# A change to a kernel

A Trainium2 kernel in raw Bass for eight cores. Each change is traced through the code before it is run; then its result is given, and at the end why.

## The inputs

From the reference program:

~~~python
D_MODEL = 1024
BATCH = 2
SEQ = 8192
DEPTH = 1
HEAD_DIM = 128
ATT_HEADS = 4
DILATED_PAIRS = ((128, 1), (512, 4), (2048, 16))
N_DIL_GROUPS = len(DILATED_PAIRS)
Q_W = N_DIL_GROUPS * ATT_HEADS * HEAD_DIM
KV_W = ATT_HEADS * HEAD_DIM
POOL_WINDOWS = (2, 4, 8, 16)
N_POOL_GROUPS = len(POOL_WINDOWS)
POOL_GROUP_DIM = 128
POOL_W = N_POOL_GROUPS * POOL_GROUP_DIM
MIX_W = KV_W + POOL_W
IN_W = Q_W + 2 * KV_W + POOL_W
BLOCK = 128
ROT_DIM = HEAD_DIM // 4
ROT_HALF = ROT_DIM // 2
ROPE_THETA = 500000.0
N_MEM = 256
X_HEADS = 4
X_W = X_HEADS * HEAD_DIM
D_FF = ((8 * D_MODEL // 3 + 255) // 256) * 256
EPS = 1e-6
NEG_INF = -1e30
kernel_name = "hybrid_pool_dilated_attn_block"
def setup_inputs(seed: int = 0) -> dict:
    key = jax.random.key(seed)
    ks = jax.random.split(key, 24)
    f32 = jnp.float32
    def w(k, shape, fan_in):
        return jax.random.normal(k, shape, f32) * (fan_in ** -0.5)
    def gain(k, shape):
        return 1.0 + 0.02 * jax.random.normal(k, shape, f32)
    x = jax.random.normal(ks[0], (BATCH, SEQ, D_MODEL), f32)
    mem = jax.random.normal(ks[1], (BATCH, N_MEM, D_MODEL), f32)
    offset = jax.random.randint(ks[2], (BATCH, 1), 0, 4096, dtype=jnp.int32)
    positions = jnp.arange(SEQ, dtype=jnp.int32)[None, :] + offset
    return {
        "x": x,
        "mem": mem,
        "positions": positions,
        "mix_norm_g": gain(ks[3], (DEPTH, D_MODEL)),
        "w_in": w(ks[4], (DEPTH, D_MODEL, IN_W), D_MODEL),
        "q_norm_g": gain(ks[5], (DEPTH, HEAD_DIM)),
        "k_norm_g": gain(ks[6], (DEPTH, HEAD_DIM)),
        "pool_w": w(ks[7], (DEPTH, N_POOL_GROUPS, POOL_GROUP_DIM, POOL_GROUP_DIM), POOL_GROUP_DIM),
        "pool_scale": gain(ks[8], (DEPTH, POOL_W)),
        "w_out": w(ks[9], (DEPTH, MIX_W, D_MODEL), MIX_W),
        "cross_norm_g": gain(ks[10], (DEPTH, D_MODEL)),
        "mem_norm_g": gain(ks[11], (DEPTH, D_MODEL)),
        "w_cq": w(ks[12], (DEPTH, D_MODEL, X_W), D_MODEL),
        "w_ckv": w(ks[13], (DEPTH, D_MODEL, 2 * X_W), D_MODEL),
        "cq_norm_g": gain(ks[14], (DEPTH, HEAD_DIM)),
        "ck_norm_g": gain(ks[15], (DEPTH, HEAD_DIM)),
        "w_co": w(ks[16], (DEPTH, X_W, D_MODEL), X_W),
        "ffn_norm_g": gain(ks[17], (DEPTH, D_MODEL)),
        "w_gate_up": w(ks[18], (DEPTH, D_MODEL, 2 * D_FF), D_MODEL),
        "w_down": w(ks[19], (DEPTH, D_FF, D_MODEL), D_FF),
    }
~~~

## The kernel

This version passes the check below. Parts that the changes do not touch are left out, as marked.

~~~python
import contextlib
import numpy as np
import concourse.bass as bass
import concourse.mybir as mybir
from concourse.bass_utils import run_bass_kernel_spmd
F32 = mybir.dt.float32
BF16 = mybir.dt.bfloat16
I32 = mybir.dt.int32
AF = mybir.ActivationFunctionType
ALU = mybir.AluOpType
N_CORES = 8
TOK = 2048
HALO = 2048
D = 1024
DFF = 2816
PI = float(np.pi)
ARENA_BYTES = 207 * 1024
KB = 1024
C_CROSS, C_MEM, C_FFN, C_CQ, C_CK, C_MIX = 0, 8, 16, 24, 25, 26
C_CQS, C_EPS = 34, 35
C_QG, C_KG = 36, 37
NCOL = 38
SC = float(128.0 ** -0.5)
EPSV = 1e-6
DBG = {}
def numbered(keys):
    return {k: i + 1 for i, k in enumerate(keys)}
UNITS = [(_T, "k") for _T in range(4)] + [(_T, "v") for _T in range(4)]
for _T in range(4, 32):
    if _T < 16:
        UNITS += [(_T, "k"), (_T, "v")]
    else:
        UNITS += [(_T, "v"), (_T, "q0"), (_T, "q1"), (_T, "q2"), (_T, "k")]
        if _T == 16:
            UNITS += [(15, "u"), (16, "u")]
        elif _T < 28:
            UNITS += [(_T, "u")]
        elif _T == 31:
            UNITS += [(t, "u") for t in range(28, 32)]
NU = len(UNITS)
UNIT = numbered(UNITS)
QK = numbered([u for u in UNITS if u[1] not in "uv"])
UU = numbered([u for u in UNITS if u[1] == "u"])
EARLY = UNITS.index((16, "v"))
def unit_bank(s):
    return s % 5 if s < EARLY else (2, 3, 4, 0, 1, 5)[(s - EARLY) % 6]
def bank_before(s):
    return max((r for r in range(s) if unit_bank(r) == unit_bank(s)), default=None)
PAIRS = []
W_SCALED = {8: 4, 9: 5, 10: 6, 11: 7, 12: 8, 13: 9, 14: 10, 15: 11}
for _T in range(32):
    PAIRS += [(_T, ("k",))] if _T < 16 else [(_T, ("q0", "q1")), (_T, ("q2", "k"))]
PAIR = numbered(PAIRS)
PAIR_OF = {(T, ws[-1]): (T, ws) for T, ws in PAIRS}
SLOTS = NU + 5
X_LOADS = [(0, 1), (1, 1), (2, 2)] + [(4 * b, 4) for b in range(1, 5)] + [(T, 2) for T in range(20, 32, 2)]
X_OF = {T0 + t: i for i, (T0, n) in enumerate(X_LOADS) for t in range(n)}
W_ORDER = [0, 1, 3, 4, 5, 2]
W_COL = {"k": 0, "v": 1, "u": 2, "q0": 3, "q1": 4, "q2": 5}
ATT = [(h, r4, g) for h in range(4) for r4 in range(4) for g in (2, 1, 0)]
NA = len(ATT)
LAG = 2
SLOTS_B = 18
def out_units(k):
    return [("o", 2 + k // 4, 2 * (k % 4)), ("o", 2 + k // 4, 2 * (k % 4) + 1)] if k < 8 else []
def cross_units(k):
    n = 2 * (k - 6)
    return [("c", n // 8, n % 8), ("c", n // 8, n % 8 + 1)] if 6 <= k < 16 else [("c", 2, oc) for oc in (4, 5, 6, 7)] if k == 16 else []
SUMS = [("o", tb, oc) for tb in range(2) for oc in range(8)]
# ... lines 70 to 73 left out
SUM = numbered(SUMS)
NORMS = ["mem", ("x", 0), ("x", 1), ("x", 2), ("x", 3), ("f", 0), ("f", 1), ("f", 2), ("f", 3)]
NORM = {n: i for i, n in enumerate(NORMS)}
NORM_SLOT = {("x", 1): 1, ("x", 2): 5, ("x", 3): 8, ("f", 0): 11, ("f", 1): 15}
SLOT_NORM = {k: n for n, k in NORM_SLOT.items()}
def norms_before_slot(k):
    return 2 + sum(1 for v in NORM_SLOT.values() if v < k)
def gu_buffer(j):
    return {0: 0, 1: 2}.get(j, 1 - j % 2)
def gu_loads(j):
    return sum(1 for i in range(j + 1) if gu_buffer(i) == gu_buffer(j))
def x_place(T):
    return 4096 * ((T // 4 + 2) % 3) + 1024 * (T % 4) if T < 16 else 2048 * ((T // 2 - 8) % 3) + 1024 * (T % 2)
def turn_bank(p):
    return 5 + p % 2 if p < 16 else 6
def pool_bank(T):
    return {30: 4, 31: 5}.get(T, 7)
def v_buffer(T):
    return T % 8 if T < 16 else T % 4
def v_stores(i, T=32):
    return 16 * sum(1 for t in range(T) if v_buffer(t) == i)
def turned_lag(T):
    return 6 if T < 31 else 5
def last_reader_of_x(T):
    return max(n for (t, _), n in UNIT.items() if t == T)
def scaled_counts(n):
    return (2 * (n + 1), 2 * (n + 1), 0) if n < 4 else (2 * (n + 1), 8 + n - 3, n - 3)
def build_program():
    nc = bass.Bass("TRN2", target_bir_lowering=False)
    dt = lambda name, shape, dtp, kind="ExternalInput": nc.dram_tensor(name, shape, dtp, kind=kind).ap()
# ... lines 104 to 125 left out
    with es:
        arena = es.enter_context(nc.sbuf_tensor("arena", [128, ARENA_BYTES // 4], F32))
        psall = es.enter_context(nc.psum_tensor("psall", [128, 8 * 512], F32))
        psb = [psall[:, i * 512:(i + 1) * 512] for i in range(8)]
        def sem(name):
            return es.enter_context(nc.semaphore(name))
        def view(off, nelem, dtp):
            sz = 2 if dtp == BF16 else 4
            assert off % 32 == 0, off
            nb = nelem * sz
            assert nb % 4 == 0 and off + nb <= ARENA_BYTES, (off, nb)
            v = arena[:, off // 4:(off + nb) // 4]
            if dtp != F32:
                v = v.bitcast(dtp)
            return v
        def ap2(v, p0, npart, col0, dims):
            pstride = v.ap[0][0]
            return bass.AP(v.tensor, v.offset + p0 * pstride + col0, [[pstride, npart]] + [list(d) for d in dims])
# ... lines 144 to 150 left out
        SS = view(6 * KB, 1024, F32)
# ... lines 152 to 154 left out
        SLAB = [28 * KB + h * 20 * KB for h in range(4)]
        KT = [view(SLAB[h], 4096, BF16) for h in range(4)]
        QT = [[view(SLAB[h] + 8 * KB + g * 4 * KB, 2048, BF16) for g in range(3)] for h in range(4)]
# ... lines 158 to 160 left out
        Z = 181 * KB + 256
# ... lines 162 to 184 left out
        VB = [164 * KB, 124 * KB]
# ... lines 186 to 213 left out
        ACTV = [183 * KB + 256 + 2 * f * KB if f < 8 else (124 + 2 * (f - 8)) * KB for f in range(22)]
# ... lines 215 to 219 left out
        outT_v = outT.rearrange("(k p) t -> p k t", p=128)
        def col(i):
            return cols[:, i:i + 1]
        def xs(T, kc):
            return xb[:, x_place(T) + kc * 128:x_place(T) + kc * 128 + 128]
        S0, RR, EP, SQ, RQ = 0, 32, 64, 96, 160
        def st(base, i, n=1):
            return stat[:, base + i:base + i + n]
        def hv(oc, tb):
            return hT[:, tb * 4096 + oc * 512: tb * 4096 + (oc + 1) * 512]
        l_x = [sem(f"l_x{i}") for i in range(len(X_LOADS))]
# ... lines 231 to 248 left out
        s_s0, s_ep, s_rrl, s_rr = [sem("s_" + n) for n in ("s0", "ep", "rrl", "rr")]
        s_sq, s_red, s_rql, s_rq, s_qs, s_rope, s_ropet = [sem("s_" + n) for n in ("sq", "red", "rql", "rq", "qs", "rope", "ropet")]
        s_vst, s_ust, s_dst, s_pooled = [sem("s_" + n) for n in ("vst", "ust", "dst", "pooled")]
# ... lines 252 to 297 left out
        def den_items(pt, g):
            if g == 2:
                return [(ap2(pt, 0, 128, hf * 128, [[256, 4], [1, 128]]), 0, [[1, 512]]) for hf in range(2)]
            if g == 1:
                return [(pt[:, 512:1024], 0, [[64, 2], [128, 4], [1, 64]]), (pt[:, 0:256], 32, [[128, 4], [1, 64]]),
                        (pt[:, 256:512], 0, [[96, 2], [128, 4], [1, 32]])]
            return [(pt[:, 0:512], 0, [[16, 8], [128, 4], [1, 16]]), (pt[:, 512:960], 8, [[16, 7], [128, 4], [1, 16]]),
                    (pt[:, 960:1024], 0, [[120, 2], [128, 4], [1, 8]])]
        GU = [(half, fg, fl, t2) for half in range(2) for fg in range(11)
              for fl, t2 in ([(0, 0), (1, 0), (0, 1), (1, 1)] if fg == 0 else [(0, 0), (0, 1), (1, 0), (1, 1)])]
        DN = [(half, og, ol, t2) for half in range(2) for og in range(4) for ol in range(2) for t2 in range(2)]
        def pe_program(pe):
            def unit(s):
# ... lines 311 to 316 left out
                if back is not None:
                    T5, what5 = UNITS[back]
                    if what5 == "v":
                        pe.wait_ge(s_vst, T5 + 1)
                    elif what5 == "u":
                        pe.wait_ge(s_ust, UU[(T5, what5)])
                    else:
                        pe.wait_ge(s_qs, QK[(T5, what5)])
                pe.wait_ge(l_x[X_OF[T]], 16)
                n0 = 2 * W_ORDER.index(c)
                new = UNITS.index(next(u for u in UNITS if u[1] == what)) == s
# ... lines 328 to 341 left out
            def gram(T):
                pe.wait_ge(l_x[X_OF[T]], 16)
                if T > 0:
                    pe.wait_ge(s_s0, T)
                for kc in range(8):
                    ins = pe.matmul(psb[7][:, 0:128], lhsT=xs(T, kc), rhs=xs(T, kc), start=kc == 0, stop=kc == 7)
                ins.then_inc(s_gram, 1)
# ... lines 349 to 362 left out
            def conv(T):
                first = T == 16
                if first:
                    pe.wait_ge(l_bm, 16)
                    pe.wait_ge(l_edge, 16)
                pe.wait_ge(s_ust, UU[(T, "u")])
                if first:
                    pe.wait_ge(s_s0, 17)
# ... lines 371 to 386 left out
            def pmm(T):
                if T == 16:
                    pe.wait_ge(s_poolw, 1)
                pe.wait_ge(s_dst, T - 15)
                for g in range(4):
                    ins = pe.matmul(psb[pool_bank(T)][:, g * 128:(g + 1) * 128], lhsT=poolw[:, g * 128:(g + 1) * 128],
                                    rhs=dst[T % 2][:, g * 128:(g + 1) * 128], start=True, stop=True)
                ins.then_inc(s_pmm, 1)
            def slot_rest(s):
                for back in (5, 3, 2):
                    if not 0 <= s - back < NU:
                        continue
                    u = UNITS[s - back]
                    if back == 5 and u in PAIR_OF:
                        turn(PAIR[PAIR_OF[u]] - 1)
                    if back == 3 and u[1] == "u" and u[0] >= 16:
                        pmm(u[0])
                    if back == 2 and u[1] == "u" and u[0] >= 16:
                        conv(u[0])
            seen = -1
            for s in range(NU):
                T = max(t for t, _ in UNITS[:s + 1])
# ... lines 409 to 414 left out
            def S_stage(u):
# ... lines 416 to 419 left out
                if u == 0:
                    pe.wait_ge(s_vst, 32)
                    pe.wait_ge(s_qs, len(QK))
                    pe.wait_ge(s_trA, 16)
                    pe.wait_ge(s_trD, 32)
                if u <= 1:
                    pe.wait_ge(s_ust, UU[(29 + 2 * u, "u")])
                for (pc, n, kst, qmv, _, _) in s_items(h, r4, g):
                    b = b0 + pc // 512
# ... lines 429 to 459 left out
            def sum_bank(u):
                x = SUM[u] - 1
                if x < 2:
                    pe.wait_ge(s_exp, NA)
                else:
                    pe.wait_ge(s_sum, x - 1)
                return psb[x % 2]
            def out_unit(tb, oc):
                bank = sum_bank(("o", tb, oc))
                if oc == 0:
                    pe.wait_ge(s_fin, 13 + tb)
                for kc in range(8):
                    if tb == 0 and oc == 0 and kc % 4 == 0:
                        pe.wait_ge(l_wout[kc // 4], 16)
                    src = attnT[:, kc * TOK + tb * 512: kc * TOK + tb * 512 + 512] if kc < 4 else \
                        pooled[:, (kc - 4) * TOK + tb * 512:(kc - 4) * TOK + tb * 512 + 512]
                    ins = pe.matmul(bank, lhsT=wout[:, kc * 1024 + oc * 128: kc * 1024 + oc * 128 + 128], rhs=src,
                                    start=kc == 0, stop=kc == 7)
                ins.then_inc(s_op, 1)
            def cross_out(tb, oc):
                bank = sum_bank(("c", tb, oc))
                if oc == 0:
                    pe.wait_ge(s_oc, 4 * (tb + 1))
                if tb == 0 and oc == 0:
                    pe.wait_ge(l_wco, 16)
                for kc in range(4):
                    ins = pe.matmul(bank, lhsT=wco[:, kc * 1024 + oc * 128: kc * 1024 + oc * 128 + 128],
                                    rhs=oc_[tb % 2][:, kc * 512:(kc + 1) * 512], start=kc == 0, stop=kc == 3)
                ins.then_inc(s_co, 1)
# ... lines 489 to 502 left out
            def mem_key(hh):
                if hh == 0:
                    pe.wait_ge(s_nrm, 8)
                if hh >= 2:
                    pe.wait_ge(s_kc, hh - 1)
                for kc in range(8):
                    if hh == 0 and kc % 4 == 0:
                        pe.wait_ge(l_wckv[kc // 4], 16)
                    ins = pe.matmul(psb[2 + hh % 2][:, 0:256], lhsT=wckv[:, kc * 1024 + hh * 128: kc * 1024 + hh * 128 + 128],
                                    rhs=memn[:, kc * 256:(kc + 1) * 256], start=kc == 0, stop=kc == 7)
                ins.then_inc(s_mk, 1)
            def mem_key_sums(hh):
                if hh >= 1:
                    pe.wait_ge(s_mkl, hh)
                pe.wait_ge(s_mksq, hh + 1)
                pe.matmul(psb[6][:, 0:256], lhsT=ones, rhs=msq[hh % 2], start=True, stop=True).then_inc(s_mkd, 1)
            def mem_value(mt):
                for kc in range(8):
                    ins = pe.matmul(psb[4 + mt], lhsT=memn[:, kc * 256 + mt * 128: kc * 256 + mt * 128 + 128],
                                    rhs=wckv[:, kc * 1024 + 512: kc * 1024 + 1024], start=kc == 0, stop=kc == 7)
                ins.then_inc(s_mv, 1)
# ... lines 524 to 536 left out
            def query_sums(k):
                if k == 0:
                    pe.wait_ge(s_mkl, 4)
                else:
                    pe.wait_ge(s_cql, k)
                pe.wait_ge(s_cqsq, k + 1)
                pe.matmul(psb[6], lhsT=ones, rhs=sqb[k % 2], start=True, stop=True).then_inc(s_cqd, 1)
            def scores(k, mt):
                hh = k % 4
                if k == 0 and mt == 0:
                    pe.wait_ge(s_vc, 1)
                if mt == 0:
                    pe.wait_ge(s_qc, k + 1)
                if 2 * k + mt > 0:
                    pe.wait_ge(s_cp, 2 * k + mt)
                pe.matmul(psb[4], lhsT=kcT[:, hh * 256 + mt * 128: hh * 256 + mt * 128 + 128], rhs=qc[k % 4],
                          start=True, stop=True).then_inc(s_cs, 1)
# ... lines 554 to 658 left out
        def turned_wait(pe, p):
            T, whats = PAIRS[p]
            if T < 16:
                pe.wait_ge(s_trD, p + 1)
            elif whats[0] == "q0":
                pe.wait_ge(s_trD, T + 1)
            else:
                pe.wait_ge(s_trA, T - 15)
        def act_program(act):
# ... lines 668 to 671 left out
            act.activation(out=ap2(SS, 0, 128, 16, ss3), in_=a3, func=AF.Sin)
            act.activation(out=ap2(SS, 0, 128, 0, ss3), in_=a3, func=AF.Sin, scale=-1.0)
            act.wait_ge(s_ang, 2)
            act.activation(out=cosT, in_=ang2, func=AF.Sin).then_inc(s_trig, 1)
            def scale_w(n, ks):
                c, hf = W_ORDER[n // 2], n % 2
                act.wait_ge(l_cols, 16)
                act.wait_ge(l_wst[n % 4], 16 * (n // 4 + 1))
                for k in ks:
                    kc = hf * 4 + k
                    act.activation(out=wch[c][:, kc * 512:(kc + 1) * 512], in_=wst[n % 4][:, k * 512:(k + 1) * 512],
                                   func=AF.Copy, scale=col(C_MIX + kc)).then_inc(s_wA, 1)
            scale_w(0, (1, 3))
            scale_w(1, (1, 3))
            def load_w(n):
                c, hf = W_ORDER[n // 2], n % 2
                nA, nD, nP = scaled_counts(n - 4)
                act.wait_ge(s_wA, nA)
                act.wait_ge(s_wD, nD)
                if nP:
                    act.wait_ge(s_wP, nP)
                act.dma_start(out=wst[n % 4], in_=w_in_d[c, hf]).then_inc(l_wst[n % 4], 16)
            def row_rms(T):
                i = T % 4
                if T >= 4:
                    act.wait_ge(s_vst, T - 3)
                act.wait_ge(s_init, 3)
                if T < 17:
                    act.wait_ge(s_s0, T + 1)
                else:
                    act.wait_ge(s_ms, T - 16)
                act.activation(out=st(RR, i), in_=st(S0, i), func=AF.Ln, bias=col(C_EPS),
                               scale=1.0 if T < 17 else 1.0 / D).then_inc(s_rrl, 1)
                act.wait_ge(s_rrl, T + 1)
                act.activation(out=st(RR, i), in_=st(RR, i), func=AF.Exp, scale=-0.5).then_inc(s_rr, 1)
            def row_square(T):
                i = T % 4
                act.wait_ge(l_row[(T + 1) % 2], 16 * ((T - 17) // 2 + 1))
                act.wait_ge(s_ep, T - 3)
                act.wait_ge(s_rrl, T - 3)
                act.activation(out=xrow[(T + 1) % 2], in_=xrow[(T + 1) % 2], func=AF.Square, accum_out=st(S0, i)).then_inc(s_ms, 1)
            def square(u):
                n = QK[u]
                act.wait_ge(s_unit, UNIT[u])
                if n > 2:
                    act.wait_ge(s_red, n - 2)
                act.activation(out=sqb1[(n - 1) % 2], in_=psb[unit_bank(UNIT[u] - 1)], func=AF.Square).then_inc(s_sq, 1)
            def inverse(p):
                T, whats = PAIRS[p]
                a = st(RQ, (p % 4) * 8, 4 * len(whats))
                act.wait_ge(s_red, QK[(T, whats[-1])])
                act.wait_ge(s_ep, T + 1)
                act.activation(out=a, in_=st(SQ, (p % 4) * 8, 4 * len(whats)), func=AF.Ln, bias=st(EP, T % 4)).then_inc(s_rql, 1)
                act.wait_ge(s_rql, p + 1)
                act.activation(out=a, in_=a, func=AF.Exp, scale=-0.5).then_inc(s_rq, 1)
            def turned(p):
                T, whats = PAIRS[p]
                if T < 16 or whats[0] == "q0":
                    return
                act.wait_ge(s_tr, p + 1)
                pb = psb[6].bitcast(BF16)
                act.activation(out=ap2(QT[0][2], 0, 128, 8 * (T - 16), [[10 * KB, 4], [128, 16], [1, 8]]),
                               in_=ap2(pb, 0, 128, 0, [[128, 4], [1, 16], [16, 8]]), func=AF.Copy, scale=col(C_QG))
                act.activation(out=ap2(KT[0], 0, 128, T * 128, [[10 * KB, 4], [1, 128]]),
                               in_=ap2(pb, 0, 128, 512, [[128, 4], [1, 128]]), func=AF.Copy, scale=col(C_KG)).then_inc(s_trA, 1)
            def evict(u):
                T, what = u
                act.wait_ge(s_unit, UNIT[u])
                act.wait_ge(s_rr, T + 1)
                if what == "v":
                    if T >= 8:
                        act.wait_ge(l_vst[v_buffer(T)], v_stores(v_buffer(T), T))
                    act.activation(out=vst[v_buffer(T)], in_=psb[unit_bank(UNIT[u] - 1)], func=AF.Copy,
                                   scale=st(RR, T % 4)).then_inc(s_vst, 1)
                else:
                    if T >= 18:
                        act.wait_ge(s_conv, min(T - 17, 16))
                    if T < 18:
                        act.wait_ge(l_vst[4 + T % 3], 32)
                    act.activation(out=ust[T % 3], in_=psb[unit_bank(UNIT[u] - 1)], func=AF.Copy,
                                   scale=st(RR, T % 4)).then_inc(s_ust, 1)
            def pool_in(T):
                act.wait_ge(s_conv, T - 15)
                if T >= 18:
                    act.wait_ge(s_pmm, T - 17)
                if T == 16:
                    act.wait_ge(l_vst[7], 32)
                act.activation(out=dst[T % 2], in_=psb[pool_bank(T)], func=AF.Copy).then_inc(s_dst, 1)
            def pool_out(T):
                act.wait_ge(s_pmm, T - 15)
                if T == 16:
                    act.wait_ge(s_poolw, 1)
                    act.wait_ge(s_trig, 1)
                act.activation(out=ap2(pooled, 0, 128, (T - 16) * 8, [[2048, 4], [128, 16], [1, 8]]),
                               in_=ap2(psb[pool_bank(T)], 0, 128, 0, [[128, 4], [8, 16], [1, 8]]), func=AF.Copy).then_inc(s_pooled, 1)
            def unit_at(s):
                return UNITS[s] if 0 <= s < NU else None
            def slot_rest(s):
                u = unit_at(s - 1)
                if u is not None and u[1] in "uv":
                    evict(u)
                elif u is not None:
                    square(u)
                for back in (6, 5):
                    w = unit_at(s - back)
                    if w in PAIR_OF and back == turned_lag(w[0]):
                        turned(PAIR[PAIR_OF[w]] - 1)
                for late, lag in ((0, 4), (1, 3)):
                    w = unit_at(s - lag)
                    if w is not None and w[1] == "u" and w[0] >= 16 and (w[0] >= 28) == bool(late):
                        pool_out(w[0])
                for late, lag in ((0, 3), (1, 2)):
                    w = unit_at(s - lag)
                    if w is not None and w[1] == "u" and w[0] >= 16 and (w[0] >= 28) == bool(late):
                        pool_in(w[0])
                if u in PAIR_OF:
                    inverse(PAIR[PAIR_OF[u]] - 1)
            seen = -1
            for s in range(NU):
                T = max(t for t, _ in UNITS[:s + 1])
                slot_rest(s)
                if T > seen:
                    seen = T
                    row_rms(T)
                if UNITS[s][1] == "q0" and 17 <= T < 31 or UNITS[s] == (16, "u"):
                    row_square(T + 1)
                if UNITS[s] == (3, "k"):
                    scale_w(2, (1, 3))
                    scale_w(3, (1, 3))
                if UNITS[s][1] == "k" and T in (4, 5):
                    load_w(2 * T - 4)
                    load_w(2 * T - 3)
                if UNITS[s][1] == "k" and T in (9, 10, 11, 12):
                    load_w(T - 1)
                if s + 1 < NU and UNITS[s][1] == "v" and T < 16:
                    if T in W_SCALED:
                        scale_w(W_SCALED[T], (0, 2))
            def den_inverse(c):
                if c == 0:
                    act.wait_ge(s_unit, NU)
                if c >= 2:
                    act.wait_ge(s_fin, c - 1)
                act.wait_ge(s_pv, 3 * c + 3)
                act.activation(out=rdt[c % 2], in_=psb[6 + c % 2], func=AF.Ln).then_inc(s_rdl, 1)
                act.wait_ge(s_rdl, c + 1)
                act.activation(out=rdt[c % 2], in_=rdt[c % 2], func=AF.Exp, scale=-1.0).then_inc(s_rd, 1)
            for u in range(NA):
                if u < 5:
# ... lines 820 to 825 left out
                b0 = 2 * (u % 2)
                act.activation(out=Pt[u % 4], in_=psall[:, b0 * 512:(b0 + 2) * 512], func=AF.Exp,
                               scale=float(128.0 ** 0.5)).then_inc(s_exp, 1)
                if u >= 5 and u % 3 == 2:
                    den_inverse((u - 5) // 3)
            den_inverse(15)
            def norm_root(name, n=512):
# ... lines 833 to 840 left out
                act.wait_ge(s_nmm, 8 * (i + 1))
                act.activation(out=rsd[i % 2][:, 0:n], in_=bank[:, 0:n], func=AF.Ln, bias=col(C_EPS), scale=1.0 / D).then_inc(s_rsl, 1)
                act.wait_ge(s_rsl, i + 1)
                act.activation(out=rsd[i % 2][:, 0:n], in_=rsd[i % 2][:, 0:n], func=AF.Exp, scale=-0.5).then_inc(s_rsd, 1)
            def mem_key(hh):
                act.wait_ge(s_mk, hh + 1)
                if hh >= 2:
                    act.wait_ge(s_mkd, hh - 1)
                act.activation(out=msq[hh % 2], in_=psb[2 + hh % 2][:, 0:256], func=AF.Square).then_inc(s_mksq, 1)
            def mem_root(hh):
                act.wait_ge(s_mkd, hh + 1)
                if hh >= 2:
                    act.wait_ge(s_kc, hh - 1)
                act.activation(out=msd[hh % 2], in_=psb[6][:, 0:256], func=AF.Ln, bias=col(C_EPS), scale=1.0 / 128).then_inc(s_mkl, 1)
                act.wait_ge(s_mkl, hh + 1)
                act.activation(out=msd[hh % 2], in_=msd[hh % 2], func=AF.Exp, scale=-0.5).then_inc(s_mkr, 1)
            def den_root(k):
                act.wait_ge(s_cpv, 2 * k + 2)
                if k >= 2:
                    act.wait_ge(s_oc, k - 1)
                act.activation(out=rdn[k % 2], in_=psb[7], func=AF.Ln).then_inc(s_crl, 1)
                act.wait_ge(s_crl, k + 1)
                act.activation(out=rdn[k % 2], in_=rdn[k % 2], func=AF.Exp, scale=-1.0).then_inc(s_crd, 1)
            def query_square(k):
                act.wait_ge(s_cq, k + 1)
                if k == 0:
                    act.wait_ge(s_mv, 2)
                if k >= 2:
                    act.wait_ge(s_cqd, k - 1)
                act.activation(out=sqb[k % 2], in_=psb[2 + k % 2], func=AF.Square).then_inc(s_cqsq, 1)
            def query_root(k):
                act.wait_ge(s_cqd, k + 1)
                if k >= 2:
                    act.wait_ge(s_qc, k - 1)
                act.activation(out=sdr[k % 2], in_=psb[6], func=AF.Ln, bias=col(C_EPS), scale=1.0 / 128).then_inc(s_cql, 1)
                act.wait_ge(s_cql, k + 1)
                act.activation(out=sdr[k % 2], in_=sdr[k % 2], func=AF.Exp, scale=-0.5).then_inc(s_cqr, 1)
            def score_exp(k, mt):
                j = 2 * k + mt
                act.wait_ge(s_cs, j + 1)
                if j >= 6:
                    act.wait_ge(s_cpv, j - 5)
                act.activation(out=Pc[j % 6], in_=psb[4], func=AF.Exp).then_inc(s_cp, 1)
            norm_root("mem", 256)
            mem_key(0)
# ... lines 886 to 920 left out
        def dve_program(dve):
            dve.memset(ones, 1.0).then_inc(s_init, 1)
            dve.wait_ge(l_cols, 16)
            dve.memset(cols[:, C_EPS:C_EPS + 1], EPSV).then_inc(s_init, 1)
            dve.memset(cols[0:32, C_QG:C_KG + 1], 1.0).then_inc(s_init, 1)
            C1 = 6.28125
            C2 = float(2 * np.pi - 6.28125)
            steps = [0]
            def chain(ins):
                steps[0] += 1
                ins.then_inc(s_angd, 1)
                dve.wait_ge(s_angd, steps[0])
# ... lines 933 to 949 left out
            def scale_w(n, ks):
                c, hf = W_ORDER[n // 2], n % 2
                dve.wait_ge(l_wst[n % 4], 16 * (n // 4 + 1))
                for k in ks:
                    kc = hf * 4 + k
                    dve.tensor_scalar(out=wch[c][:, kc * 512:(kc + 1) * 512], in0=wst[n % 4][:, k * 512:(k + 1) * 512],
                                      scalar1=col(C_MIX + kc), scalar2=None, op0=ALU.mult).then_inc(s_wD, 1)
            scale_w(0, (0, 2))
            scale_w(1, (0, 2))
            dve.tensor_scalar(out=cols[:, C_CQS:C_CQS + 1], in0=cols[:, C_CQ:C_CQ + 1], scalar1=SC, scalar2=None,
                              op0=ALU.mult).then_inc(s_cqs, 1)
            def row_sum(T):
                i = T % 4
                if T == 0:
                    dve.wait_ge(l_ident, 16)
                if T >= 4:
                    dve.wait_ge(s_rr, T - 3)
                    whats = ("k",) if T - 4 < 16 else ("q2", "k")
                    dve.wait_ge(s_rq, PAIR[(T - 4, whats)])
                if T < 17:
                    dve.wait_ge(s_gram, T + 1)
                    dve.scalar_tensor_tensor(out=junkD, in0=psb[7][:, 0:128], scalar=1.0 / D, in1=ident, op0=ALU.mult, op1=ALU.mult,
                                             accum_out=st(S0, i)).then_inc(s_s0, 1)
                    dve.wait_ge(s_s0, T + 1)
                else:
                    dve.wait_ge(s_ms, T - 16)
                dve.tensor_scalar(out=st(EP, i), in0=st(S0, i), scalar1=128 * EPSV if T < 17 else 128 * EPSV / D, scalar2=128 * EPSV * EPSV,
                                  op0=ALU.mult, op1=ALU.add).then_inc(s_ep, 1)
            def reduce(u):
                n = QK[u]
                T, what = u
                pair = next(p for p in PAIRS if p[0] == T and what in p[1])
                p, j = PAIR[pair] - 1, pair[1].index(what)
                dve.wait_ge(s_sq, n)
                if p >= 4:
                    dve.wait_ge(s_rql, p - 3)
                dve.tensor_reduce(out=st(SQ, (p % 4) * 8 + j * 4, 4), in_=sqb1[(n - 1) % 2].rearrange("p (h d) -> p h d", h=4),
                                  axis=mybir.AxisListType.X, op=ALU.add).then_inc(s_red, 1)
            def normed(p):
                T, whats = PAIRS[p]
                dve.wait_ge(s_rq, p + 1)
                if p >= 3:
                    dve.wait_ge(s_tr, p - 2)
                for j, what in enumerate(whats):
                    bank = unit_bank(UNIT[(T, what)] - 1)
                    dve.tensor_tensor(out=ap2(qs[p % 3], 0, 128, j * 512, [[128, 4], [1, 128]]),
                                      in0=ap2(psb[bank], 0, 128, 0, [[128, 4], [1, 128]]),
                                      in1=ap2(stat, 0, 128, RQ + (p % 4) * 8 + j * 4, [[1, 4], [0, 128]]), op=ALU.mult).then_inc(s_qs, 1)
            def turned(p):
# ... lines 999 to 1009 left out
                if T < 16:
                    dve.tensor_scalar(out=ap2(KT[0], 0, 128, T * 128, [[10 * KB, 4], [1, 128]]),
                                      in0=ap2(pb, 0, 128, 0, [[128, 4], [1, 128]]), scalar1=col(C_KG), scalar2=None,
                                      op0=ALU.mult).then_inc(s_trD, 1)
                else:
                    for g in range(2):
                        ins = dve.tensor_scalar(out=ap2(QT[0][g], 0, 128, 8 * (T - 16), [[10 * KB, 4], [128, 16], [1, 8]]),
                                                in0=ap2(pb, 0, 128, g * 512, [[128, 4], [1, 16], [16, 8]]), scalar1=col(C_QG),
                                                scalar2=None, op0=ALU.mult)
                    ins.then_inc(s_trD, 1)
            def slot_rest(s):
                if 2 <= s < NU + 2 and UNITS[s - 2] in PAIR_OF:
                    normed(PAIR[PAIR_OF[UNITS[s - 2]]] - 1)
                if 1 <= s < NU + 1 and UNITS[s - 1][1] not in "uv":
                    reduce(UNITS[s - 1])
                for back in (6, 5):
                    if 0 <= s - back < NU and UNITS[s - back] in PAIR_OF and back == turned_lag(UNITS[s - back][0]):
                        turned(PAIR[PAIR_OF[UNITS[s - back]]] - 1)
            seen = -1
            for s in range(NU):
                T = max(t for t, _ in UNITS[:s + 1])
                slot_rest(s)
                if T > seen:
                    seen = T
                    row_sum(T)
                if UNITS[s] == (3, "k"):
                    scale_w(2, (0, 2))
                    scale_w(3, (0, 2))
                if UNITS[s][1] == "v" and T < 16:
                    if T in W_SCALED:
                        scale_w(W_SCALED[T], (1,))
                    if T == 15:
                        dve.wait_ge(l_psc, 16)
                        dve.wait_ge(l_pwf, 16)
                        dve.tensor_tensor(out=poolw, in0=pwf, in1=psc, op=ALU.mult).then_inc(s_poolw, 1)
            def mask(u):
                h, r4, g = ATT[u]
                pt = Pt[u % 4]
# ... lines 1048 to 1062 left out
            def finish(c):
                h, r4 = c // 4, c % 4
                if c == 0:
                    dve.wait_ge(s_unit, NU)
                dve.wait_ge(s_rd, c + 1)
                dve.tensor_tensor(out=attnT[:, h * 2048 + r4 * 512:h * 2048 + (r4 + 1) * 512], in0=psb[4 + c % 2], in1=rdt[c % 2],
                                  op=ALU.mult).then_inc(s_fin, 1)
# ... lines 1070 to 1076 left out
            def add(u):
                kind, tb, oc = u
                if kind == "o":
                    if oc == 0:
                        dve.wait_ge(l_h[tb], 16)
                    dve.wait_ge(s_op, 8 * tb + oc + 1)
                else:
                    dve.wait_ge(s_co, 8 * tb + oc + 1)
                dve.tensor_tensor(out=hv(oc, tb), in0=psb[(SUM[u] - 1) % 2], in1=hv(oc, tb), op=ALU.add).then_inc(s_sum, 1)
            def norm_mul(name, kc, dst_, src, gcol, n=512):
                i = NORM[name]
                if kc == 0:
                    dve.wait_ge(s_rsd, i + 1)
                dve.scalar_tensor_tensor(out=dst_, in0=src, scalar=col(gcol + kc), in1=rsd[i % 2][:, 0:n], op0=ALU.mult,
                                         op1=ALU.mult).then_inc(s_nrm, 1)
            def cross_mul(tb, kcs):
                for kc in kcs:
                    if kc == 0 and tb >= 2:
                        dve.wait_ge(s_cq, 4 * (tb - 1))
                    norm_mul(("x", tb), kc, hn[tb % 2][:, kc * 512:(kc + 1) * 512], hv(kc, tb), C_CROSS)
            def mem_mul(kcs):
                for kc in kcs:
                    norm_mul("mem", kc, memn[:, kc * 256:(kc + 1) * 256], memf[:, kc * 256:(kc + 1) * 256], C_MEM, 256)
            def ffn_mul(tb, kcs):
                for kc in kcs:
                    if kc == 0 and tb == 0:
                        dve.wait_ge(s_op, 32)
                    if kc == 0 and tb == 2:
                        dve.wait_ge(s_u, 44)
                    norm_mul(("f", tb), kc, hnh[:, kc * 1024 + tb % 2 * 512: kc * 1024 + tb % 2 * 512 + 512], hv(kc, tb), C_FFN)
            def key(hh):
                dve.wait_ge(s_mkr, hh + 1)
                dve.scalar_tensor_tensor(out=kcT[:, hh * 256:(hh + 1) * 256], in0=psb[2 + hh % 2][:, 0:256], scalar=col(C_CK),
                                         in1=msd[hh % 2], op0=ALU.mult, op1=ALU.mult).then_inc(s_kc, 1)
            def query(k):
                if k == 0:
                    dve.wait_ge(s_cqs, 1)
                if k >= 4:
                    dve.wait_ge(s_cs, 2 * (k - 3))
                dve.wait_ge(s_cqr, k + 1)
                dve.scalar_tensor_tensor(out=qc[k % 4], in0=psb[2 + k % 2], scalar=col(C_CQS), in1=sdr[k % 2],
                                         op0=ALU.mult, op1=ALU.mult).then_inc(s_qc, 1)
            def crossed(k):
                tb, hh = k // 4, k % 4
                if k == 0:
                    dve.wait_ge(s_mkd, 4)
                if hh == 0 and tb >= 2:
                    dve.wait_ge(s_co, 8 * (tb - 1))
                dve.wait_ge(s_crd, k + 1)
                dve.tensor_tensor(out=oc_[tb % 2][:, hh * 512:(hh + 1) * 512], in0=psb[5], in1=rdn[k % 2],
                                  op=ALU.mult).then_inc(s_oc, 1)
# ... lines 1128 to 1165 left out
            def down(on):
                half, og, ol, t2 = DN[on]
                tb = half * 2 + t2
                oc = og * 2 + ol
                if on >= 3:
                    dve.wait_ge(l_ost[on % 3], 16 * (on // 3))
                dve.wait_ge(s_dn, on + 1)
                dve.tensor_tensor(out=ost[on % 3], in0=psb[on % 2], in1=hv(oc, tb), op=ALU.add).then_inc(s_ost, 1)
# ... lines 1174 to 1193 left out
        def pool_program(pool):
            def wload(out, in_, s):
                pool.dma_start(out=out, in_=in_, max_dma_last_dim=4096).then_inc(s, 16)
            def load_x(i):
                T0, n = X_LOADS[i]
                o = xb[:, x_place(T0):x_place(T0) + n * 1024].rearrange("p (t c) -> p t c", t=n)
                if 12 <= T0 < 22:
                    pool.wait_ge(s_unit, max(last_reader_of_x(t) for t in range(T0 - 12, T0 - 12 + n)))
                elif T0 >= 22:
                    pool.wait_ge(s_unit, max(last_reader_of_x(t) for t in (T0 - 6, T0 - 5)))
                pool.dma_start(out=o, in_=xt_d[T0:T0 + n].rearrange("t p c -> p t c")).then_inc(l_x[i], 16)
            load_x(0)
            wload(ident, cb_d, l_ident)
            load_x(1)
            load_x(2)
            load_x(3)
            load_x(4)
            def scale_w(n, ks):
                c, hf = W_ORDER[n // 2], n % 2
                pool.wait_ge(l_cols, 16)
                pool.wait_ge(l_wst[n % 4], 16 * (n // 4 + 1))
                for k in ks:
                    kc = hf * 4 + k
                    pool.tensor_scalar(out=wch[c][:, kc * 512:(kc + 1) * 512], in0=wst[n % 4][:, k * 512:(k + 1) * 512],
                                       scalar1=col(C_MIX + kc), scalar2=None, op0=ALU.mult).then_inc(s_wP, 1)
            def rope(p):
                T, whats = PAIRS[p]
                nh = 4 * len(whats)
                q_, tg, t1, t2 = qs[p % 3], rt1[0], rt1[1], rt2[p % 2]
                src = ap2(q_, 0, 128, 0, [[128, nh], [16, 2], [1, 16]])
# ... lines 1224 to 1238 left out
                pool.tensor_tensor(out=ap2(t1, 0, 128, 0, t3), in0=ap2(tg, 0, 128, 0, t3), in1=cc, op=ALU.mult).then_inc(s_ropet, 1)
                pool.tensor_tensor(out=ap2(t2, 0, 128, 0, t3), in0=swp, in1=sn, op=ALU.mult).then_inc(s_ropet, 1)
                pool.wait_ge(s_ropet, 3 * p + 3)
                pool.tensor_tensor(out=src, in0=ap2(t1, 0, 128, 0, t3), in1=ap2(t2, 0, 128, 0, t3), op=ALU.add).then_inc(s_rope, 1)
            def slot_rest(s):
                if 0 <= s - 2 < NU and UNITS[s - 2] in PAIR_OF:
                    rope(PAIR[PAIR_OF[UNITS[s - 2]]] - 1)
            seen = -1
            for s in range(NU):
                T = max(t for t, _ in UNITS[:s + 1])
                if T > seen:
                    seen = T
                    if T % 4 == 1 and 3 <= T // 4 + 2 < 6:
                        load_x(X_OF[4 * (T // 4 + 2)])
                    if T % 2 and 19 <= T <= 27:
                        load_x(X_OF[T + 3])
                    if T == 18:
                        wload(mk16, mask_d[:, 0:256], l_mk16)
                        wload(mk4, mask_d[:, 256:1280], l_mk4)
                        wload(mk1_0, mask_d[:, 1280:2304], l_mk10)
                slot_rest(s)
                if UNITS[s][1] == "v" and T < 16:
                    if T in W_SCALED:
                        scale_w(W_SCALED[T], (3,))
                    if T == 8:
                        wload(Bm, bm_d[:, 0:1024], l_bm)
                        wload(Bedge, bm_d[:, 1024:1152], l_edge)
            slot_rest(NU)
            slot_rest(NU + 1)
            pool.wait_ge(s_unit, NU)
            wload(view(142 * KB, 3072, BF16), mask_d[:, 2304:5376], l_mk1)
            pool.wait_ge(s_tr, len(PAIRS))
            pool.wait_ge(s_rope, len(PAIRS))
            pool.wait_ge(s_conv, 16)
# ... lines 1273 to 1283 left out
            def square(name, kc, src, n=512):
                i = NORM[name]
                if i > 0:
                    pool.wait_ge(s_nmm, 8 * (i - 1) + kc + 1)
                pool.tensor_tensor(out=rsq[kc][:, 0:n], in0=src, in1=src, op=ALU.mult).then_inc(s_nsq, 1)
            def out_squares(tb):
                for kc in range(8):
                    pool.wait_ge(s_sum, SUM[("o", tb, kc)])
                    square(("x", tb), kc, hv(kc, tb))
            def cross_squares(tb, kcs=range(8)):
                for kc in kcs:
                    pool.wait_ge(s_sum, SUM[("c", tb, kc)])
                    square(("f", tb), kc, hv(kc, tb))
# ... lines 1297 to 1302 left out
            def load_gu(j):
                if j == 0:
                    pool.wait_ge(s_nrm, 8)
                if j == 1:
                    pool.wait_ge(s_op, 32)
                if j == 2:
                    pool.wait_ge(s_cq, 16)
                if j == 3:
                    pool.wait_ge(s_u, 4)
                if j >= 4:
                    pool.wait_ge(s_u, 4 * (j - 1))
                wload(wgu[gu_buffer(j)], w_gu_d[j % 11], l_wgu[gu_buffer(j)])
            def load_dn(m):
                if m == 0:
                    pool.wait_ge(s_op, 32)
                if m == 1:
                    pool.wait_ge(s_co, 32)
                if m >= 2:
                    pool.wait_ge(s_dn, 4 * (m - 1))
                wload(wdn[m % 2], w_d_d[m % 4], l_wdn[m % 2])
# ... lines 1323 to 1342 left out
        def sp_program(sp):
            def load_w(n):
                c, hf = W_ORDER[n // 2], n % 2
                sp.dma_start(out=wst[n % 4], in_=w_in_d[c, hf]).then_inc(l_wst[n % 4], 16)
            def store_v(T):
                sp.wait_ge(s_vst, T + 1)
                sp.dma_start(out=v_dram[:, T * 128:(T + 1) * 128, :].rearrange("h t d -> t h d"),
                             in_=vst[v_buffer(T)].rearrange("p (h d) -> p h d", h=4)).then_inc(l_vst[v_buffer(T)], 16)
            def load_row(T):
                if T < 19:
                    sp.wait_ge(s_unit, last_reader_of_x(13 if T == 17 else 15))
                else:
                    sp.wait_ge(s_ms, T - 18)
                sp.dma_start(out=xrow[(T + 1) % 2], in_=xn_d[T - 16]).then_inc(l_row[(T + 1) % 2], 16)
            sp.dma_start(out=tab, in_=tab_d).then_inc(l_tab, 16)
            sp.dma_start(out=cols, in_=cols_d).then_inc(l_cols, 16)
            load_w(0)
            load_w(1)
            sp.wait_ge(l_x[1], 16)
            load_w(2)
            load_w(3)
            for T in range(32):
                store_v(T)
                if T == 14:
                    load_row(17)
                if 16 <= T < 30:
                    load_row(T + 2)
                if T == 8:
                    sp.wait_ge(s_ang, 2)
                    sp.dma_start(out=psc, in_=psc_d).then_inc(l_psc, 16)
                    sp.dma_start(out=pwf, in_=pw_d).then_inc(l_pwf, 16)
            def load_v(h):
                i = h % 2
                vd = v_dram[h]
                if h == 0:
                    for b in range(8):
                        sp.wait_ge(l_vst[b], v_stores(b))
                if h == 0:
                    sp.wait_ge(s_ms, 15)
                if h <= 1:
                    sp.wait_ge(s_unit, max(last_reader_of_x(t) for t in range(20, 28)))
                if h == 1:
                    sp.wait_ge(s_unit, NU)
                if h >= 2:
                    sp.wait_ge(s_pv, 12 * (h - 1))
                sp.dma_start(out=v16[i].rearrange("p (a c) -> p a c", a=2),
                             in_=vd.rearrange("(a p r) d -> p a (r d)", a=2, r=16)).then_inc(l_v16[i], 16)
                sp.dma_start(out=v4[i].rearrange("p (a c) -> p a c", a=5),
                             in_=vd[1536:4096].rearrange("(a p r) d -> p a (r d)", a=5, r=4)).then_inc(l_v4[i], 16)
                sp.dma_start(out=v1[i].rearrange("p (a c) -> p a c", a=17),
                             in_=vd[1920:4096].rearrange("(a p) d -> p a d", a=17)).then_inc(l_v1[i], 16)
            def load_h(tb):
                sp.wait_ge(s_S, 12 * min(tb + 2, 4))
                sp.dma_start(out=hT[:, tb * 4096:(tb + 1) * 4096], in_=xr_d[tb]).then_inc(l_h[tb], 16)
            load_v(0)
            load_v(1)
# ... lines 1399 to 1401 left out
            load_h(1)
            sp.wait_ge(s_pv, 36)
            sp.dma_start(out=memf, in_=mem_d).then_inc(l_memf, 16)
            load_h(2)
            load_h(3)
            for on, (half, og, ol, t2) in enumerate(DN):
                oc, tb = og * 2 + ol, half * 2 + t2
                sp.wait_ge(s_ost, on + 1)
                sp.dma_start(out=outT_v[:, oc, tb * 512:(tb + 1) * 512], in_=ost[on % 3]).then_inc(l_ost[on % 3], 16)
            for i in range(3):
                sp.wait_ge(l_ost[i], 16 * len(range(i, 32, 3)))
        s_angd = sem("s_angd")
        with nc.Block() as block:
            @block.tensor
            def _(e):
                pe_program(e)
            @block.scalar
            def _(e):
                act_program(e)
            @block.vector
            def _(e):
                dve_program(e)
            @block.gpsimd
            def _(e):
                pool_program(e)
            @block.sync
            def _(e):
                sp_program(e)
    return nc
def _tile_w(w, ncols_group):
    K, N = w.shape
    kc = K // 128
    ng = N // ncols_group
    t = w.reshape(kc, 128, ng, ncols_group).transpose(2, 1, 0, 3).reshape(ng, 128, kc * ncols_group)
    return np.ascontiguousarray(t)
def _order(n):
    return np.arange(n).reshape(n // 16, 4, 4).transpose(2, 1, 0).reshape(n)
# ... lines 1439 to 1459 left out
    def ok(qrel):
        d = qrel[None, :] - k
        return ((d >= 0) & (d <= 128)).astype(f32)
# ... lines 1463 to 1486 left out
_NC_CACHE = {}
def kernel(x, mem, positions, mix_norm_g, w_in, q_norm_g, k_norm_g, pool_w, pool_scale, w_out,
# ... lines 1489 to 1493 left out
    B, S, _ = x.shape
# ... lines 1495 to 1511 left out
    def colmat(v):
        v = np.asarray(v, f32).reshape(-1)
        return v.reshape(-1, 128).T
# ... lines 1515 to 1561 left out
~~~

## The check

Each version is built for the chip and then run in the instruction-level simulator with its race detector on. The run must end, and the outputs must be finite and agree with the reference within bounds. A version can fail by a data race, a semaphore race, a deadlock, NaN or inf, wrong values, a read of memory that it has not written, or a refusal by the build. The simulator fills memory that was never written with NaN and refuses most reads of bytes that still belong to an earlier tile.

## Change 1, to the kernel above

~~~diff
--- before.py
+++ after.py
@@ -25,8 +25,8 @@
 DBG = {}
 def numbered(keys):
     return {k: i + 1 for i, k in enumerate(keys)}
-UNITS = [(_T, "k") for _T in range(4)] + [(_T, "v") for _T in range(4)]
-for _T in range(4, 32):
+UNITS = [(_T, "k") for _T in range(8)] + [(_T, "v") for _T in range(8)]
+for _T in range(8, 32):
     if _T < 16:
         UNITS += [(_T, "k"), (_T, "v")]
     else:
@@ -53,7 +53,7 @@
 PAIR = numbered(PAIRS)
 PAIR_OF = {(T, ws[-1]): (T, ws) for T, ws in PAIRS}
 SLOTS = NU + 5
-X_LOADS = [(0, 1), (1, 1), (2, 2)] + [(4 * b, 4) for b in range(1, 5)] + [(T, 2) for T in range(20, 32, 2)]
+X_LOADS = [(0, 1), (1, 1), (2, 2), (4, 2), (6, 2)] + [(4 * b, 4) for b in range(2, 5)] + [(T, 2) for T in range(20, 32, 2)]
 X_OF = {T0 + t: i for i, (T0, n) in enumerate(X_LOADS) for t in range(n)}
 W_ORDER = [0, 1, 3, 4, 5, 2]
 W_COL = {"k": 0, "v": 1, "u": 2, "q0": 3, "q1": 4, "q2": 5}
@@ -693,17 +693,18 @@
                 act.dma_start(out=wst[n % 4], in_=w_in_d[c, hf]).then_inc(l_wst[n % 4], 16)
             def row_rms(T):
                 i = T % 4
-                if T >= 4:
-                    act.wait_ge(s_vst, T - 3)
+                if T >= 8:
+                    act.wait_ge(s_vst, T - 7)
                 act.wait_ge(s_init, 3)
                 if T < 17:
                     act.wait_ge(s_s0, T + 1)
                 else:
                     act.wait_ge(s_ms, T - 16)
-                act.activation(out=st(RR, i), in_=st(S0, i), func=AF.Ln, bias=col(C_EPS),
+                rr = st(RR, T % 8)
+                act.activation(out=rr, in_=st(S0, i), func=AF.Ln, bias=col(C_EPS),
                                scale=1.0 if T < 17 else 1.0 / D).then_inc(s_rrl, 1)
                 act.wait_ge(s_rrl, T + 1)
-                act.activation(out=st(RR, i), in_=st(RR, i), func=AF.Exp, scale=-0.5).then_inc(s_rr, 1)
+                act.activation(out=rr, in_=rr, func=AF.Exp, scale=-0.5).then_inc(s_rr, 1)
             def row_square(T):
                 i = T % 4
                 act.wait_ge(l_row[(T + 1) % 2], 16 * ((T - 17) // 2 + 1))
@@ -742,14 +743,14 @@
                     if T >= 8:
                         act.wait_ge(l_vst[v_buffer(T)], v_stores(v_buffer(T), T))
                     act.activation(out=vst[v_buffer(T)], in_=psb[unit_bank(UNIT[u] - 1)], func=AF.Copy,
-                                   scale=st(RR, T % 4)).then_inc(s_vst, 1)
+                                   scale=st(RR, T % 8)).then_inc(s_vst, 1)
                 else:
                     if T >= 18:
                         act.wait_ge(s_conv, min(T - 17, 16))
                     if T < 18:
                         act.wait_ge(l_vst[4 + T % 3], 32)
                     act.activation(out=ust[T % 3], in_=psb[unit_bank(UNIT[u] - 1)], func=AF.Copy,
-                                   scale=st(RR, T % 4)).then_inc(s_ust, 1)
+                                   scale=st(RR, T % 8)).then_inc(s_ust, 1)
             def pool_in(T):
                 act.wait_ge(s_conv, T - 15)
                 if T >= 18:
@@ -795,12 +796,12 @@
                     row_rms(T)
                 if UNITS[s][1] == "q0" and 17 <= T < 31 or UNITS[s] == (16, "u"):
                     row_square(T + 1)
-                if UNITS[s] == (3, "k"):
+                if UNITS[s] == (7, "k"):
                     scale_w(2, (1, 3))
                     scale_w(3, (1, 3))
-                if UNITS[s][1] == "k" and T in (4, 5):
-                    load_w(2 * T - 4)
-                    load_w(2 * T - 3)
+                if UNITS[s] in ((1, "v"), (3, "v")):
+                    load_w(UNITS[s][0] + 3)
+                    load_w(UNITS[s][0] + 4)
                 if UNITS[s][1] == "k" and T in (9, 10, 11, 12):
                     load_w(T - 1)
                 if s + 1 < NU and UNITS[s][1] == "v" and T < 16:
@@ -1032,7 +1033,7 @@
                 if T > seen:
                     seen = T
                     row_sum(T)
-                if UNITS[s] == (3, "k"):
+                if UNITS[s] == (7, "k"):
                     scale_w(2, (0, 2))
                     scale_w(3, (0, 2))
                 if UNITS[s][1] == "v" and T < 16:
@@ -1208,6 +1209,7 @@
             load_x(2)
             load_x(3)
             load_x(4)
+            assert X_LOADS[5] == (8, 4)
             def scale_w(n, ks):
                 c, hf = W_ORDER[n // 2], n % 2
                 pool.wait_ge(l_cols, 16)
@@ -1248,8 +1250,8 @@
                 T = max(t for t, _ in UNITS[:s + 1])
                 if T > seen:
                     seen = T
-                    if T % 4 == 1 and 3 <= T // 4 + 2 < 6:
-                        load_x(X_OF[4 * (T // 4 + 2)])
+                    if T == 9:
+                        load_x(X_OF[16])
                     if T % 2 and 19 <= T <= 27:
                         load_x(X_OF[T + 3])
                     if T == 18:
@@ -1257,6 +1259,10 @@
                         wload(mk4, mask_d[:, 256:1280], l_mk4)
                         wload(mk1_0, mask_d[:, 1280:2304], l_mk10)
                 slot_rest(s)
+                if UNITS[s] == (6, "k"):
+                    load_x(X_OF[8])
+                if UNITS[s] == (4, "v"):
+                    load_x(X_OF[12])
                 if UNITS[s][1] == "v" and T < 16:
                     if T in W_SCALED:
                         scale_w(W_SCALED[T], (3,))
@@ -1358,7 +1364,7 @@
             sp.dma_start(out=cols, in_=cols_d).then_inc(l_cols, 16)
             load_w(0)
             load_w(1)
-            sp.wait_ge(l_x[1], 16)
+            sp.wait_ge(l_x[2], 16)
             load_w(2)
             load_w(3)
             for T in range(32):
~~~

### Trace

1. The diff, hunk by hunk.
 - `UNITS`: keys for T 0..7, then values for T 0..7, then `(T,"k"),(T,"v")` from T=8. This touches slots, `unit_bank`, UNIT and QK.
 - `X_LOADS`: block (4,4) becomes (4,2),(6,2), which shifts the `l_x` indices.
 - `row_rms`/`evict`: RR columns are taken modulo 8, and the reuse wait becomes `s_vst >= T-7` from T=8.
 - ACT loop: `scale_w(2/3)` moves to (7,"k"), and `load_w(4..7)` moves to (1,"v") and (3,"v").
 - DVE loop: `scale_w(2/3)` moves to (7,"k").
 - Pool start: an assert is added, and load indices 3 and 4 now mean T 4..7.
 - Pool loop: the `T % 4 == 1` rule is replaced by `if T == 9`, and loads of 8 and 12 are added after (6,"k") and (4,"v").
 - SP: the wait becomes `l_x[2]`.

2. Unit numbering. Slots 0..7 are k0..k7, 8..15 are v0..v7, and 16..31 alternate k and v for T 8..15. `UNITS.index((16,"v"))` is 8+8+16 = 32; before it was 4+4+24 = 32. So EARLY and NU are the same and the banks stay `s % 5`. QK, PAIR and the `s_vst` order all run in T order, so the thresholds `T5 + 1` and `QK[...]` still name the right increments.

3. Do eight keys in a row stall the pipeline?
 - PE unit 5 uses bank 0 and its predecessor is slot 0, so it needs `s_qs >= 1`. `normed(0)` is in DVE slot 2, after `inverse(0)` in ACT slot 1.
 - `normed(p)` for p>=3 waits `s_tr >= p-2`. That is turn p-3, in PE slot p+2, and its rope is in Pool slot p-1.
 - `row_sum(4)` in slot 4 waits `s_rr >= 1` and `s_rq >= 1`, both produced in earlier ACT slots.
 - A middle trip, p=6: DVE slot 8 needs turn 3 in PE slot 8. The bank-turning order uses `turned` with lag 6, so turned(1) is in DVE slot 7.
 No cycle shows in the printed lines. The bodies of `turn` and `turned` are partly left out.

4. Is RR with eight columns safe? RR=32 gives columns 32..39, and EP begins at 64, so there is no overlap. `row_rms(8)` is in slot 16 and waits `s_vst >= 1`; v0 was evicted in ACT slot 9. `row_rms(15)` is in slot 30 and waits for 8, reached by v7's eviction in slot 16. T=23 reuses column 7 of T=15, whose `(15,"u")` reader is earlier on the same engine and is covered by the wait `s_ms >= T-16` in `row_rms`, since `row_square(23)`, a later ACT instruction, makes that increment. S0 and EP stay modulo 4, held by `s_rr >= T-3` and the `s_rq` wait in `row_sum`, and S0 from T=17 by the `s_ep` and `s_rrl` waits in `row_square`. Nothing breaks here.

5. Weights. The v weights (n=2,3) are scaled at slot 7 on ACT and DVE, one slot before (0,"v") at slot 8. `load_w(4)` at (1,"v") needs `scaled_counts(0)` = (2,2,0), met by the start-up `scale_w(0)`. `load_w(5)` needs (4,4,0), also met. `load_w(6)` and `load_w(7)` at (3,"v"), slot 11, need 6 and 8, met by slot 7. `W_SCALED[8] = 4` then finds the second load of `wst[0]`. The SP wait on `l_x[2]` is met by the start-up `load_x(2)`. These counts close.

6. Which entry of `X_LOADS` is issued where? The new list, by index: 0 (0,1), 1 (1,1), 2 (2,2), 3 (4,2), 4 (6,2), 5 (8,4), 6 (12,4), 7 (16,4), 8 (20,2), 9 (22,2), 10 (24,2), 11 (26,2), 12 (28,2), 13 (30,2).
 - Start: 0..4.
 - After slot 6: `load_x(X_OF[8])` = 5. It has no wait, and its bytes 4096..8191 (in elements) had no earlier tile of x.
 - After slot 12, (4,"v"): `load_x(X_OF[12])` = 6. It waits `s_unit >= 12`, the count of (3,"v") at index 11, and overwrites T 0..3. That is correct.
 - T=9, slot 18: `load_x(X_OF[16])` = 7. It waits `s_unit >= 16`, the count of (7,"v"), and overwrites T 4..7. That is correct.
 - `if T % 2 and 19 <= T <= 27: load_x(X_OF[T + 3])`: T=19 gives 22, 21 gives 24, 23 gives 26, 25 gives 28, 27 gives 30, thus indices 9..13.
 Index 8 does not appear.

7. Did the old rule issue it? `if T % 4 == 1 and 3 <= T // 4 + 2 < 6: load_x(X_OF[4 * (T // 4 + 2)])`. T=5 gives 3, hence 12. T=9 gives 4, hence 16. T=13 gives 5, hence `X_OF[20]`. T=17 gives 6 and is refused. So the old rule made three loads. The new code replaces the ones for 12 and 16, and the one for 20 at T=13 has no successor. The branch `12 <= T0 < 22` in `load_x` still caters for T0=20, but nothing calls it with that entry.

8. Could another place issue it? `load_x` is local to `pool_program`, and the Pool slot loop is printed whole: its other calls are `wload`, `slot_rest` and `scale_w`. The left-out Pool lines are inside `rope` or after `pool.wait_ge(s_unit, NU)`, too late to serve unit (20,"v"). The printed SP and ACT lines up to that unit hold no load of `xt_d`.

9. Consequence. `unit(s)` executes `pe.wait_ge(l_x[X_OF[T]], 16)`. For (20,"v"), X_OF[20] = 8 and `l_x[8]` stays at 0. PE stops there for good. `s_unit` never reaches NU, so Pool, DVE (`finish`) and ACT (`den_inverse`) all stay in their waits. The wait shields the stale bytes: x of T=20 is never read unloaded, so neither wrong values nor NaN come first.

10. Remaining places. Could a race come before? The moved loads have `s_unit` waits that cover all readers: `gram` and units of T 0..3 precede `s_unit` 12 on PE, which completes matmuls in order according to the Trainium skill. The evictions into `vst[v_buffer(T)]` keep their `l_vst` waits from T=8. The assert holds, since `X_LOADS[5]` is (8,4). One more `l_x` semaphore (14 against 13) is added; the total is not printed in full.

11. Weighing. The missing load of T0=20 is certain on every schedule and leaves a PE wait with no increment. No earlier race or refusal shows in the printed lines. The forecast is a hang at unit (20,"v").

Verdict before the run: it deadlocks (chance of passing: 2 in 100).

### Result

The version deadlocked.

~~~text
DeadlockException: Deadlock detected!
simulate(): machine quiescent with 5 timeline(s) still parked — deadlock:
  Core 0: PE is stuck at I-1028 (EventSemaphore, just before kernel.py:339): l_x8 (Sem108) is 0 and must be >= 16. Nothing found on this core adds to it.
  Core 0: DVE is stuck at I-9244 (EventSemaphore, just before kernel.py:987): s_sq (Sem182) is 32 and must be >= 33. ACT I-7433 (Activation, kernel.py:719) would add 1, but comes 10 instructions after I-7423, where ACT is stuck; 47 more instructions would add to it.
  Core 0: ACT is stuck at I-7423 (EventSemaphore, just before kernel.py:745): s_unit (Sem165) is 57 and must be >= 58. PE I-1036 (Matmult, kernel.py:339) would add 1, but comes 8 instructions after I-1028, where PE is stuck; 71 more instructions would add to it.
  Core 0: SP is stuck at I-11150 (EventSemaphore, just before kernel.py:1355): s_vst (Sem189) is 20 and must be >= 21. ACT I-7426 (Activation, kernel.py:745) would add 1, but comes 3 instructions after I-7423, where ACT is stuck; 11 more instructions would add to it.
  Core 0: PL is stuck at I-10601 (EventSemaphore, just before kernel.py:1237): s_qs (Sem186) is 32 and must be >= 34. DVE I-9255 (TensorTensor, kernel.py:996) would add 1, but comes 11 instructions after I-9244, where DVE is stuck; 47 more instructions would add to it.
~~~

## Trying a fix

Steps 6 to 9 found this fault: l_x8 (Sem108) is the semaphore of X_LOADS[8] = (20, 2), and PE, having completed 57 units, waits on it for (20,"v"). The repair must issue that load once at its old place, T == 13, where load_x already waits for the readers of T 8 and 9.

~~~diff
--- before.py
+++ after.py
@@ -1251,6 +1251,6 @@
                 if T > seen:
                     seen = T
-                    if T == 9:
-                        load_x(X_OF[16])
+                    if T in (9, 13):
+                        load_x(X_OF[T + 7])
                     if T % 2 and 19 <= T <= 27:
                         load_x(X_OF[T + 3])
~~~

T=9 still names block 16 and T=13 now names block 20, so each of indices 0 to 13 is issued once. The new load waits for s_unit >= 20, the count of (9,"v"), long reached at slot 26, and replaces only T 8 and 9. No space or semaphore is added. What remains is a fault after slot 57 that the stop hid, such as one in the RR columns modulo 8; the ACT order there looks sound. Chance of passing: 91 in 100.

The patched version passed the check.

The run confirms that the one missing load was the only fault the check meets; it was not run on a chip. The patch cures the fault by giving `l_x[8]` its increment, behind the wait that guards the readers of T 8 and 9. It gives up no part of the change: the eight-key order and the moved loads of 8 and 12 stay.

## Why change 1 failed

The deciding rule comes from the code: a semaphore wait needs an increment, so every entry of `X_LOADS` whose `l_x` is waited for needs a call of `load_x`. Before the change the trip of the old rule at T=13 supplied it for T0=20. The Trainium skill's guide to hangs lists unsatisfiable semaphore waits as a cause, so a chip would hang too; not run.

The trace in hindsight. The forecast was right and reached the real cause. Steps 6 and 7 decided it.

Step 9 is false in one part: "Pool, DVE (`finish`) and ACT (`den_inverse`) all stay in their waits". They park far earlier: ACT waits for `s_unit` 58 in `evict`, DVE for `s_sq` 33 in `reduce`, and Pool for `s_qs` 34, likely in `rope` for the first pair of T=20.

Step 3 rested partly on the left-out `turn` and `turned`. The first result shows the pipeline running through 57 units, and the patched version passed, which settles it. The build also accepted the added `l_x` semaphore, the doubt in step 10. Step 10 is too broad where it says that the moved loads have `s_unit` waits: the load of T 8 to 11, moved behind `(6, "k")`, has none, as step 6 says, and needs none, since no earlier tile of x held its place.

To carry over. When a rule that issues several loads is replaced by individual calls, list every trip on which the old rule fired and match each entry of the load table to exactly one call. A waited-for entry with no call hangs its reader.
